# A change to a kernel

A Trainium2 kernel in raw Bass. Each change is traced through the code before it is run; then its result is given, and at the end why.

## The inputs

From the reference program:

~~~python
D_MODEL = 1024
BATCH = 1
SEQ = 512
DEPTH = 1
D_MIX = D_MODEL
N_GROUPS = 4
GROUP_W = D_MIX // N_GROUPS
A_HEADS = 4
A_QK_DIM = GROUP_W // A_HEADS // 2
A_V_DIM = 2 * A_QK_DIM
B_HEADS = 4
B_HEAD_DIM = GROUP_W // B_HEADS
MOBA_BLOCK = 256
MOBA_TOPK = 3
C_HEADS = 4
C_V_DIM = GROUP_W // C_HEADS
C_K_DIM = C_V_DIM // 2
GLA_RANK = 16
GLA_TAU = 16.0
GLA_CHUNK = 64
D_WIDTH = GROUP_W
D_BLOCKS = 4
D_BLOCK_DIM = D_WIDTH // D_BLOCKS
CONV_W = 4
LRU_C = 8.0
N_EXPERTS = 32
TOP_K = 4
D_FF = D_MODEL
SWIGLU_ALPHA = 1.702
SWIGLU_LIMIT = 7.0
MOE_BLOCK = 128
Q_BLOCK = 128
EPS = 1e-6
A_Q = A_HEADS * 2 * A_QK_DIM
A_K = A_HEADS * 2 * A_QK_DIM
A_V = A_HEADS * A_V_DIM
B_Q = GROUP_W
B_K = GROUP_W
B_V = GROUP_W
C_Q = C_HEADS * C_K_DIM
C_K = C_HEADS * C_K_DIM
C_V = C_HEADS * C_V_DIM
C_G = GLA_RANK
C_R = C_HEADS * C_V_DIM
D_X = D_WIDTH
D_G = D_WIDTH
D_IN = A_Q + A_K + A_V + B_Q + B_K + B_V + C_Q + C_K + C_V + C_G + C_R + D_X + D_G
DEPTH_2 = 2
NSA_HEADS = 8
N_SELECT = 16
def setup_inputs(seed=0):
    out = dict(first_inputs(seed))
    for name, value in second_inputs(seed + 1).items():
        if name != "x":
            out[name + "_2"] = value
    return out
def setup_inputs(seed=0):
    import zlib
    import numpy as np
    out = dict(_drawn_inputs(seed))
    spreads = {}
    factors = {'a_q_gain': 6.613,
     'a_k_gain': 6.739,
     'a_lam_q1': 2.844,
     'a_lam_k1': 4.531,
     'a_lam_q2': 200.0,
     'b_q_gain': 8.0,
     'b_k_gain': 8.0,
     'c_b_g': 6.244,
     'c_out_gain': 6.771,
     'd_b_a': 8.0,
     'd_b_x': 8.0,
     'router_b': 4.732,
     'exp_b_up': 8.0,
     'exp_b_down': 8.0,
     'cmp_pos_k_2': 7.894,
     'mla_q_norm_2': 8.0,
     'mla_kv_norm_2': 3.315,
     'nsa_out_norm_2': 4.198,
     'mla_out_norm_2': 4.234,
     'mlp_norm_2': 2.885}
    for name, (base, spread) in spreads.items():
        noise = np.random.default_rng([zlib.crc32(name.encode()), seed]).standard_normal(out[name].shape)
        drawn = base * np.exp(spread * noise) if base else spread * noise
        out[name] = __import__('jax').numpy.asarray(drawn.astype(out[name].dtype))
    for name, factor in factors.items():
        out[name] = (out[name] * factor).astype(out[name].dtype)
    return out
~~~

## The kernel

This version passes the check below. Parts that the changes do not touch are left out, as marked.

~~~python
import math
from contextlib import ExitStack, contextmanager
import numpy as np
import concourse.bass as bass
from concourse import mybir
F32 = mybir.dt.float32
BF16 = mybir.dt.bfloat16
F32R = mybir.dt.float32r
I32 = mybir.dt.int32
U32 = mybir.dt.uint32
ALU = mybir.AluOpType
ACT = mybir.ActivationFunctionType
X = mybir.AxisListType.X
P = 128
S = 512
NT = S // P
D = 1024
# ... lines 18 to 20 left out
COL = 512
# ... lines 22 to 33 left out
NE, TOPK, FF = 32, 4, 1024
BR = 64
MAXB = S * TOPK // BR + NE
# ... lines 37 to 41 left out
H2, G2, R2, DK2 = 8, 2, 4, 64
CB, CS, CHID = 32, 16, 256
NCMP = S // CS - 1
CPAD = 32
# ... lines 46 to 49 left out
    def __init__(self, mm, m, n, evac, eng, chunk=None, finish=None, needs=None):
        self.mm, self.m, self.n, self.evac, self.eng, self.chunk = mm, m, n, evac, eng, chunk
# ... lines 52 to 57 left out
class Chain:
    def __init__(self, engine, sem):
        self.engine, self.sem, self.n = engine, sem, 0
    def __call__(self, instruction):
        self.n += 1
        instruction.then_inc(self.sem, 1)
        self.engine.wait_ge(self.sem, self.n)
# ... lines 65 to 73 left out
    out["iota"] = np.tile(np.arange(P, dtype=f32), (P, 1))
    out["place_no"] = (1 + TOPK * tok.reshape(NT, P).T[:, :, None] + np.arange(TOPK)).reshape(P, NT * TOPK).astype(f32)
    out["spare_no"] = (1 + TOPK * S + p[:, None] % BR).astype(f32)
    out["row_no"] = np.tile((p % BR).astype(f32), (P, 1))
# ... lines 78 to 84 left out
        inv = (1.0 / (np.float32(10000.0) ** (np.arange(0, dim, 2, dtype=f32) / np.float32(dim)))).astype(f32)
# ... lines 86 to 120 left out
NARROW = 256
# ... lines 122 to 126 left out
    _, parts = k.plan[n]
# ... lines 128 to 132 left out
def load_chunks(k, sp, last_key):
    limit = k.chunk_no[last_key] + SLOTS if last_key is not None else SLOTS - 1
    while k.next_load <= min(limit, k.load_end):
        n = k.next_load
        if n >= SLOTS:
            sp.wait_ge(k.groups_done, k.last_group[n - SLOTS])
        base = (n % SLOTS) * SLOT
        for off, size, src, width in k.plan[n][1]:
            sp.dma_start(k.ring[:, base + off:base + off + size].rearrange("p (k n) -> p k n", n=width),
                         src).then_inc(k.ring_loaded[n % SLOTS], 16)
        k.next_load += 1
# ... lines 144 to 156 left out
        bank = [ctx.enter_context(nc.psum_tensor(f"{name}_bank{i}", [P, COL], F32)) for i in range(banks)]
        block = ctx.enter_context(nc.Block())
        @block.sync
        def _(sp):
            if last_key is not None:
                load_chunks(k, sp, last_key)
# ... lines 163 to 184 left out
        def _(act):
            evacuate(act, "act")
        @block.vector
        def _(dve):
            evacuate(dve, "dve")
# ... lines 190 to 198 left out
    at = k.w_split[:, k.split_no[key] % 2, :, 0:w.shape[1] * w.shape[2]].rearrange("p s (k n) -> p s k n", n=w.shape[2])
# ... lines 200 to 215 left out
        bank = [ctx.enter_context(nc.psum_tensor(f"{name}_bank{i}", [P, COL], F32)) for i in range(banks)]
        block = ctx.enter_context(nc.Block())
# ... lines 218 to 221 left out
        def _(sp):
            load_chunks(k, sp, last_key)
# ... lines 224 to 266 left out
        def _(act):
            def split(c):
                (w,), halves = chunk_view(k, chunks[c]), split_chunk(k, chunks[c])
                wait_chunk(k, act, chunks[c])
                if c >= 2:
                    act.wait_ge(k.groups_done, k.last_group[k.chunk_no[chunks[c - 2]]])
                for _, at in pieces(c):
                    nc.scalar.activation(halves.hi[:, at], w[:, at], ACT.Copy).then_inc(hi_made, 1)
            work(act, "act", split)
        @block.vector
        def _(dve):
            def split(c):
                (w,), halves = chunk_view(k, chunks[c]), split_chunk(k, chunks[c])
                for piece, at in pieces(c):
                    dve.wait_ge(hi_made, piece + 1)
                    nc.vector.tensor_tensor(halves.lo[:, at], w[:, at], halves.hi[:, at].bitcast(F32), ALU.subtract).then_inc(lo_made, 1)
            work(dve, "dve", split)
def copy_to(k, dst, scale=None, bias=None):
# ... lines 285 to 305 left out
        turned = nc.alloc_semaphore(f"{name}_turned")
        taken = [nc.alloc_semaphore(f"{name}_taken_{e}") for e in ("act", "dve")]
        bank = [ctx.enter_context(nc.psum_tensor(f"{name}_bank{i}", [P, COL], F32)) for i in range(4)]
        block = ctx.enter_context(nc.Block())
        @block.sync
        def _(sp):
            if last_key is not None:
                load_chunks(k, sp, last_key)
        @block.tensor
        def _(pe):
            for n, (src, _, _, _) in enumerate(blocks):
                if n >= 4:
                    pe.wait_ge(taken[n % 2], (n - 4) // 2 + 1)
                w = src[0].shape[-1] if len(src[0].shape) == 2 else src[0].shape[1] * src[0].shape[2]
                for t in range(NT):
                    tr = nc.tensor.transpose(bank[n % 4][:w, t * P:(t + 1) * P], src[t], k.ident[:])
                tr.then_inc(turned, 1)
# ... lines 323 to 331 left out
        def _(act):
            take(act, 0)
        @block.vector
        def _(dve):
            take(dve, 1)
# ... lines 337 to 339 left out
        turned, hi_made, lo_made = (nc.alloc_semaphore(f"{name}_{s}") for s in ("turned", "hi_made", "lo_made"))
        bank = [ctx.enter_context(nc.psum_tensor(f"{name}_bank{i}", [P, COL], F32)) for i in range(8)]
        block = ctx.enter_context(nc.Block())
        sources = [(src, dst, 1.0) for src, dst in ready] + [(bank[n][:], dst, factor) for n, (_, dst, factor) in enumerate(blocks)]
        @block.tensor
        def _(pe):
            for n, (src, _, _) in enumerate(blocks):
                for t in range(NT):
                    tr = nc.tensor.transpose(bank[n][:, t * P:(t + 1) * P], src[t], k.ident[:])
                tr.then_inc(turned, 1)
        @block.scalar
        def _(act):
            for n, (src, dst, factor) in enumerate(sources):
                if n >= len(ready):
                    act.wait_ge(turned, n - len(ready) + 1)
                nc.scalar.activation(dst.hi, src, ACT.Copy, scale=factor).then_inc(hi_made, 1)
        @block.vector
        def _(dve):
            for n, (src, dst, factor) in enumerate(sources):
                dve.wait_ge(hi_made, n + 1)
                nc.vector.scalar_tensor_tensor(dst.lo, src, factor, dst.hi.bitcast(F32), ALU.mult, ALU.subtract).then_inc(lo_made, 1)
# ... lines 361 to 363 left out
        squared, summed, rooted, step = (nc.alloc_semaphore(f"{name}_{s}") for s in ("squared", "summed", "rooted", "step"))
        most = max(v.shape[1] * v.shape[2] * v.shape[3] for v, _ in groups)
        sq = ctx.enter_context(nc.sbuf_tensor(f"{name}_sq", [P, 2, most], F32))
        count = [v.shape[1] * v.shape[2] for v, _ in groups]
        at = [sum(count[:i]) for i in range(len(groups) + 1)]
        ss, rms, inv = (ctx.enter_context(nc.sbuf_tensor(f"{name}_{s}", [P, at[-1]], F32)) for s in ("ss", "rms", "inv"))
        block = ctx.enter_context(nc.Block())
# ... lines 371 to 378 left out
        def _(act):
            for i, (v, _) in enumerate(groups):
                if i >= 2:
                    act.wait_ge(summed, i - 1)
                nc.scalar.activation(square_of(i), v, ACT.Square).then_inc(squared, 1)
            for w, span in zip(widths, spans):
                c = slice(at[span[0]], at[span[-1] + 1])
                act.wait_ge(summed, span[-1] + 1)
                nc.scalar.activation(rms[:, c], ss[:, c], ACT.Sqrt, bias=k.eps[:], scale=1.0 / w).then_inc(rooted, 1)
# ... lines 388 to 406 left out
    n_parts, per = len(parts), w // P
    with ExitStack() as ctx:
        squared, rooted, inverted, scaled = (nc.alloc_semaphore(f"{name}_{s}") for s in ("squared", "rooted", "inverted", "scaled"))
        turned, taken, lo_taken = (nc.alloc_semaphore(f"{name}_{s}") for s in ("turned", "taken", "lo_taken"))
# ... lines 411 to 415 left out
        inv = ctx.enter_context(nc.sbuf_tensor(f"{name}_inv", [P, NT * n_parts], F32))
        bank = [ctx.enter_context(nc.psum_tensor(f"{name}_bank{i}", [P, COL], F32)) for i in range(ND)]
        block = ctx.enter_context(nc.Block())
        rows = [(t, i) for t in range(NT) for i in range(n_parts)]
# ... lines 420 to 423 left out
        def _(sp):
            if store is not None:
                for t in range(NT):
                    sp.wait_ge(scaled, t + 1)
                    sp.dma_start(store[t * P:(t + 1) * P, :], parts[0][1][:, t, :]).then_inc(stored, 16)
                sp.wait_ge(stored, 16 * NT)
# ... lines 430 to 488 left out
        def _(pe):
            for n, (t, i) in enumerate(rows if dst is not None else []):
                pe.wait_ge(scaled, n + 1)
                for j in range(per):
                    tr = nc.tensor.transpose(bank[i * per + j][:, t * P:(t + 1) * P], parts[i][1][:, t, j * P:(j + 1) * P], k.ident[:])
                    if t == NT - 1:
                        tr.then_inc(turned, 1)
def columns_of(src, c0, w):
    return [src[:, t, c0:c0 + w] for t in range(NT)]
def attention_stage(k, name, steps, scale, pair, lam=None, gated=False, last_key=None):
# ... lines 499 to 502 left out
        def sem(s):
            return nc.alloc_semaphore(f"{name}_{s}")
        def sb(s, shape):
            return ctx.enter_context(nc.sbuf_tensor(f"{name}_{s}", shape, F32))
        scores_ready, bias_ready, exp_ready = sem("scores"), sem("bias"), sem("exp")
        weights_ready, turned = sem("weights"), sem("turned")
        taken_act, taken_dve, values_ready, out_taken = sem("taken_act"), sem("taken_dve"), sem("values"), sem("out")
        step_dve, inverted = sem("step"), sem("inverted")
# ... lines 511 to 513 left out
        top = sb("top", [P, 2, maps])
        neg = sb("neg", [P, 2, maps])
        total = sb("total", [P, 4, maps])
        inv = sb("inv", [P, 4, maps])
        lam_inv = sb("lam_inv", [P, 2, 1]) if pair else None
        sc = [ctx.enter_context(nc.psum_tensor(f"{name}_s{b}", [P, maps, COL], F32)) for b in range(2)]
        tr = [ctx.enter_context(nc.psum_tensor(f"{name}_t{b}", [P, COL], F32)) for b in range(2)]
        ov = [ctx.enter_context(nc.psum_tensor(f"{name}_o{b}", [P, COL], F32)) for b in range(2)]
        block = ctx.enter_context(nc.Block())
        n_steps = len(steps)
        @block.sync
        def _(sp):
            if last_key is not None:
                load_chunks(k, sp, last_key)
        @block.tensor
        def _(pe):
            def scores(n):
                st, b = steps[n], n % 2
                nk = P * (st.i + 1)
                if n >= 2:
                    pe.wait_ge(exp_ready, maps * (n - 1))
                for m in range(maps):
                    nc.tensor.matmul(sc[b][:, m, 0:nk], st.q[m], st.k[m][:, 0:nk], start=True, stop=False)
                for m in range(maps):
                    mm = nc.tensor.matmul(sc[b][:, m, nk - P:nk], k.ident_half[:], k.causal_half[:], start=False, stop=True)
                mm.then_inc(scores_ready, 1)
# ... lines 540 to 670 left out
        def sb(s, shape):
            return ctx.enter_context(nc.sbuf_tensor(s, shape, F32))
        def sem(s):
            return nc.alloc_semaphore(s)
# ... lines 675 to 677 left out
        loaded = {e: sem(f"small_{e}_loaded") for e in ("sp", "act")}
# ... lines 679 to 681 left out
        taken = {e: sem(f"mod_taken_{e}") for e in ("act", "dve")}
        turned, step = sem("mod_turned"), sem("mod_step")
        bank = [ctx.enter_context(nc.psum_tensor(f"mod_bank{i}", [P, COL], F32)) for i in range(4)]
        turn_bank = ctx.enter_context(nc.psum_tensor("mod_turn_bank", [P, COL], F32))
        block = ctx.enter_context(nc.Block())
# ... lines 687 to 711 left out
        def _(pool):
            run(pool, "pool")
            pool.wait_ge(loaded["pool"], 16 * len(share["pool"]))
# ... lines 715 to 750 left out
        def _(act):
            run(act, "act")
            act.wait_ge(c_loaded, 32)
            nc.scalar.activation(cond[:], c_col[:], ACT.Silu).then_inc(activated, 1)
            take(act, "act", 0, lambda dst, src: nc.scalar.activation(dst, src, ACT.Copy))
            act.wait_ge(loaded["act"], 16 * len(share["act"]))
# ... lines 757 to 782 left out
    def feature_major(n, lo, dst, rows=P):
        w = split_chunk(k, ("in1", n))
        mm = [(w[:, j, lo:lo + P], k.hT[:, j, :]) for j in range(ND)]
# ... lines 786 to 799 left out
def lambda_stage(k):
    nc = k.nc
    with ExitStack() as ctx:
        dots = nc.alloc_semaphore("lam_dots")
        raised = nc.alloc_semaphore("lam_raised")
        step = nc.alloc_semaphore("lam_step")
# ... lines 806 to 808 left out
        block = ctx.enter_context(nc.Block())
        @block.vector
        def _(dve):
            chain = Chain(dve, step)
            chain(nc.vector.tensor_tensor(prod[:], k.lam_q[:], k.lam_k[:], ALU.mult))
            nc.vector.tensor_reduce(dot[:], prod[:], X, ALU.add).then_inc(dots, 1)
            dve.wait_ge(raised, 1)
            chain(nc.vector.tensor_tensor(k.lam[:], e[:, 0:1], e[:, 1:2], ALU.subtract))
            chain(nc.vector.tensor_scalar(k.lam[:], k.lam[:], LAM_INIT, None, ALU.add))
        @block.scalar
        def _(act):
            act.wait_ge(dots, 1)
            nc.scalar.activation(e[:], dot[:], ACT.Exp).then_inc(raised, 1)
def gla_stages(k, tok, fm, glow, a):
    nc = k.nc
    qs = C_DK ** -0.5
    with ExitStack() as ctx:
        def sb(s, shape):
            return ctx.enter_context(nc.sbuf_tensor(f"gla_{s}", shape, F32))
# ... lines 828 to 832 left out
        with ExitStack() as inner:
            def sem(s):
                return nc.alloc_semaphore(f"gla_{s}")
            soft, cum, raised, zeroed, step, astep = sem("soft"), sem("cum"), sem("raised"), sem("zeroed"), sem("step"), sem("astep")
# ... lines 837 to 840 left out
            def _(pool):
                nc.gpsimd.memset(qsub[:], 0.0).then_inc(zeroed, 1)
                nc.gpsimd.memset(k.gla_state[:], 0.0).then_inc(zeroed, 1)
# ... lines 844 to 885 left out
        with ExitStack() as inner:
            def sem(s):
                return nc.alloc_semaphore(f"gla2_{s}")
# ... lines 889 to 892 left out
            spread, raised, keys, att_ready, masked, turned, copied, state_ready, updated, out_ready, out_taken, step = (
# ... lines 894 to 902 left out
            def _(act):
                for t in range(NT):
                    act.wait_ge(spread, t + 1)
                    nc.scalar.activation(ksub[:, t % 2], ksub[:, t % 2], ACT.Exp, scale=-1.0).then_inc(raised, 1)
            @block.vector
            def _(dve):
# ... lines 909 to 917 left out
                for t in range(NT):
# ... lines 919 to 927 left out
                    for h in range(C_HEADS):
                        last = nc.vector.tensor_tensor(
# ... lines 930 to 942 left out
                    for h in range(C_HEADS):
                        r, e = slice(h * C_DK, (h + 1) * C_DK), slice(h * C_DV, (h + 1) * C_DV)
                        last = nc.vector.scalar_tensor_tensor(k.gla_state[r, e], k.gla_state[r, e], k.gla_tile_decay[r, t:t + 1],
# ... lines 946 to 974 left out
def gla_gate_stage(k, tok):
    nc = k.nc
    with ExitStack() as ctx:
        opened = nc.alloc_semaphore("gla_opened")
        scaled = nc.alloc_semaphore("gla_scaled")
        r = ctx.enter_context(nc.sbuf_tensor("gla_silu", [P, NT, 256], F32))
        block = ctx.enter_context(nc.Block())
        @block.scalar
        def _(act):
            nc.scalar.activation(r[:], tok[:, :, CR:CR + 256], ACT.Silu).then_inc(opened, 1)
        @block.vector
        def _(dve):
            dve.wait_ge(opened, 1)
            nc.vector.tensor_tensor(tok[:, :, OUT_C:OUT_C + 256], tok[:, :, OUT_C:OUT_C + 256], r[:], ALU.mult).then_inc(scaled, 1)
def lru_stages(k, dxg):
    nc = k.nc
    with ExitStack() as ctx:
        def sb(s, shape):
            return ctx.enter_context(nc.sbuf_tensor(f"lru_{s}", shape, F32))
        xc, gates = sb("xc", [P, 2, S]), sb("gates", [P, 2, 2, S])
# ... lines 995 to 998 left out
            def _(dve):
                chain = Chain(dve, step)
                for j in range(2):
                    chain(nc.vector.tensor_scalar(xc[:, j, :], dxg[:, j, :], k.conv_w[:, CONV_W - 1, j:j + 1],
                                                  k.conv_b[:, j:j + 1], ALU.mult, ALU.add))
                    for back in range(1, CONV_W):
                        chain(nc.vector.scalar_tensor_tensor(xc[:, j, back:], dxg[:, j, :S - back],
                                                             k.conv_w[:, CONV_W - 1 - back, j:j + 1], xc[:, j, back:],
                                                             ALU.mult, ALU.add))
# ... lines 1008 to 1010 left out
        with ExitStack() as inner:
            def sem(s):
                return nc.alloc_semaphore(f"lru_{s}")
# ... lines 1014 to 1034 left out
            def _(dve):
# ... lines 1036 to 1039 left out
                for j in range(2):
                    last = nc.vector.tensor_scalar(la[:, j, :], gates[:, 0, j, :], lam[:, j:j + 1], None, ALU.mult)
# ... lines 1042 to 1076 left out
def part1(k, a):
# ... lines 1078 to 1080 left out
    with ExitStack() as ctx:
        tok = ctx.enter_context(nc.sbuf_tensor("tok1", [P, NT, 2048], F32))
# ... lines 1083 to 1085 left out
        with split_hT(k, "hT_in1"):
            with nc.sbuf_tensor("xn1", [P, NT, D], F32) as xn:
                norm_turn_stage(k, "norm1", [(k.x, xn, k.scale1, k.shift1)], k.hT)
            with nc.sbuf_tensor("in1_w", narrow, F32R) as k.w_split:
                project1_stage(k, tok, fm, glow, dxg)
        lru_stages(k, dxg)
        with nc.sbuf_tensor("qk1", [P, 8, S], F32) as qk:
# ... lines 1093 to 1121 left out
        with split_hT(k, "hT_out1"):
# ... lines 1123 to 1125 left out
            with nc.sbuf_tensor("out1_w", narrow, F32R) as k.w_split, nc.sbuf_tensor("gated", [P, NARROW], F32) as k.gated:
                out_stage(k, "out1", [("out1", n) for n in range(D // NARROW)], NARROW, k.mod[:, 0, :])
def second_norm_stages(k, h2_dram):
    nc = k.nc
    with nc.sbuf_tensor("h2", [P, NT, D], F32) as h2:
        norm_turn_stage(k, "norm2", [(k.x, h2, None, None)], k.hT, gain=k.mod[:, 2, :], shift_row=k.mod[:, 1, :], store=h2_dram)
def route_stages(k, a):
    nc = k.nc
    with ExitStack() as ctx:
        def sb(s, shape, dt=F32):
            return ctx.enter_context(nc.sbuf_tensor(f"route_{s}", shape, dt))
        def sem(s):
            return nc.alloc_semaphore(f"route_{s}")
# ... lines 1139 to 1152 left out
        row_f, blk_f = sb("row_f", [P, NT * TOPK]), sb("blk_f", [P, NT * TOPK])
        row_hot, blk_hot = sb("row_hot", [P, NT * TOPK, P]), sb("blk_hot", [P, NT * TOPK, MAXB + 1])
        step, logits_ready, masked, ranked, scaled, raised, rows_ready, lists_ready = (
            sem(s) for s in ("step", "logits", "masked", "ranked", "scaled", "raised", "rows", "lists"))
        l_bank, r_bank, c_bank, t_bank = ps("l_bank"), ps("r_bank"), ps("c_bank"), ps("t_bank")
        block = ctx.enter_context(nc.Block())
        @block.sync
        def _(sp):
            for c in range(CHUNKS):
                sp.dma_start(k.expert_chunk(c, 0), expert_source(a, 0, c)).then_inc(k.expert_loaded[c], 16)
        @block.tensor
        def _(pe):
# ... lines 1165 to 1172 left out
                for s in range(t + 1):
                    nc.tensor.matmul(r_bank[:, t * NE:(t + 1) * NE], k.upper_strict[:] if s == t else k.ones[:], mask[:, s, :],
                                     start=(s == 0), stop=(s == t))
# ... lines 1176 to 1183 stand in the diff
        def _(act):
            act.wait_ge(scaled, 1)
            nc.scalar.activation(e[:], e[:], ACT.Exp).then_inc(raised, 1)
        @block.vector
        def _(dve):
            chain = Chain(dve, step)
# ... lines 1190 to 1194 left out
            nc.vector.tensor_tensor(e[:], best[:, :, 0:TOPK], best[:, :, 0:1].to_broadcast([P, NT, TOPK]), ALU.subtract).then_inc(scaled, 1)
            chain(nc.vector.tensor_copy(ids[:], best_id[:, :, 0:TOPK]))
            for t in range(NT):
                chain(nc.vector.tensor_tensor(hot[:, t], k.iota[:, 0:NE].unsqueeze(1).to_broadcast([P, TOPK, NE]),
                                              ids[:, t, :].unsqueeze(2).to_broadcast([P, TOPK, NE]), ALU.is_equal))
            nc.vector.tensor_reduce(mask[:], hot[:].rearrange("p t k e -> p t e k"), X, ALU.add).then_inc(masked, 1)
            dve.wait_ge(raised, 1)
# ... lines 1202 to 1207 left out
            for n in range(1, S // BR):
                chain(nc.vector.scalar_tensor_tensor(blocks[:], count[:], float(n * BR), blocks[:], ALU.is_gt, ALU.add))
            chain(nc.vector.tensor_tensor_scan(ends[:], k.ones[:, 0:NE], blocks[:], 0.0, ALU.mult, ALU.add))
            chain(nc.vector.tensor_tensor(start[:], ends[:], blocks[:], ALU.subtract))
# ... lines 1212 to 1214 left out
            chain(nc.vector.tensor_tensor(place[:], r_bank[:, 0:NT * NE].rearrange("p (t e) -> p t e", e=NE),
                                          start[:].unsqueeze(1).to_broadcast([P, NT, NE]), ALU.add))
            for t in range(NT):
                chain(nc.vector.tensor_tensor(prod[:, t], hot[:, t], place[:, t, :].unsqueeze(1).to_broadcast([P, TOPK, NE]), ALU.mult))
            chain(nc.vector.tensor_reduce(dest[:], prod[:], X, ALU.add))
            chain(nc.vector.tensor_copy(dest_i[:], dest[:].rearrange("p t k -> p (t k)")))
            chain(nc.vector.tensor_single_scalar(row_i[:], dest_i[:], BR - 1, ALU.bitwise_and))
            chain(nc.vector.tensor_single_scalar(blk_i[:], dest_i[:], int(math.log2(BR)), ALU.arith_shift_right))
# ... lines 1223 to 1234 stand in the diff
            chain(nc.vector.scalar_tensor_tensor(spare[:], spare[:], -1.0, number[:], ALU.add, ALU.add))
            chain(nc.vector.tensor_scalar(spare[:], spare[:], 2.0, k.half_no[:], ALU.mult, ALU.add))
            chain(nc.vector.tensor_copy(k.row_place[:], spare[:]))
            chain(nc.vector.tensor_scalar(number[:], number[:], -1.0, 0.0, ALU.add, ALU.max))
# ... lines 1239 to 1241 left out
            chain(nc.vector.tensor_scalar(number[:], number[:], 2.0, k.half_no[:], ALU.mult, ALU.add))
# ... lines 1243 to 1252 left out
def expert_stage(k, a, h2_dram, y_dram):
    nc = k.nc
    halves = [slice(BR * h, BR * h + BR) for h in range(2)]
    with ExitStack() as ctx:
        def sem(s):
            return nc.alloc_semaphore(f"moe_{s}")
        def sb(s, shape, dt=F32):
            return ctx.enter_context(nc.sbuf_tensor(f"moe_{s}", shape, dt))
# ... lines 1261 to 1264 left out
        loaded = k.expert_loaded
        rows, y = k.hT[:, 0, :], k.hT[:, 1, :]
        rowsT, hidT = (k.hT[:, n, :].rearrange("p (j r) -> p j r", r=P) for n in (2, 3))
        gate, lin, sig, hid = (k.hT[:, n, :].rearrange("p (h n) -> p h n", n=UNITS) for n in range(4, 8))
        index, place = sb("index", [P, 1], U32), sb("place", [P, 1], U32)
# ... lines 1270 to 1277 left out
        y_ready, y_free, step = sem("y_ready"), sem("y_free"), sem("step")
# ... lines 1279 to 1281 left out
        block = ctx.enter_context(nc.Block())
# ... lines 1283 to 1289 left out
        def _(sp):
# ... lines 1291 to 1294 left out
            def load(e, u):
                sp.wait_ge(bias_spread, e * 2)
                load_bias(e)
                last_but_one, last = first_block(sp, e - 1), first_block(sp, e)
# ... lines 1299 to 1344 left out
        def _(pe):
            def turn_rows():
                for j in range(4):
                    tr = nc.tensor.transpose(turn_r[:, j * P:(j + 1) * P], rows[:, j * P:(j + 1) * P], k.ident[:])
# ... lines 1349 to 1357 left out
            def turn_hidden(b, half):
                pe.wait_ge(hid_ready, b * 2 + (half + 1))
                pe.wait_ge(hid_taken, b * 2 + (half + 1))
                for j in range(2):
                    tr = nc.tensor.transpose(turn_h[half][:, j * P:(j + 1) * P], hid[:, half, j * P:(j + 1) * P], k.ident[:])
# ... lines 1363 to 1391 left out
        def _(act):
# ... lines 1393 to 1397 left out
            with act.Fori(0, NE) as e:
                with act.Fori(first_block(act, e), first_block(act, e + 1)) as b:
# ... lines 1400 to 1402 left out
                    for half in range(2):
# ... lines 1404 to 1407 left out
                        nc.scalar.activation(hidT[:, 2 * half:2 * half + 2, :], turn_h[half][:, 0:2 * P].rearrange("p (j r) -> p j r", r=P),
                                             ACT.Copy).then_inc(hid_taken, 1)
        @block.vector
        def _(dve):
            dve.nop().then_inc(up_taken, 4)
            nc.vector.memset(y, 0.0).then_inc(y_ready, 1)
            with dve.Fori(0, NE) as e:
                dve.wait_ge(bias_spread, e * 2 + 2)
                with dve.Fori(first_block(dve, e), first_block(dve, e + 1)) as b:
                    for half in range(2):
                        g, l = gate[:, half], lin[:, half]
                        dve.wait_ge(chunk_done, b * CHUNKS + (CHUNKS + 2 * half + 1))
                        nc.vector.tensor_tensor(g, up[2 * half][:, 0:UNITS], bias[:, half * UNITS:(half + 1) * UNITS], ALU.add).then_inc(up_taken, 1)
# ... lines 1421 to 1423 left out
                        nc.vector.tensor_tensor(l, up[2 * half + 1][:, 0:UNITS], bias[:, COL + half * UNITS:COL + (half + 1) * UNITS], ALU.add).then_inc(up_taken, 1)
# ... lines 1425 to 1429 left out
                        nc.vector.scalar_tensor_tensor(hid[:, half], l, 1.0, g, ALU.add, ALU.mult).then_inc(hid_ready, 1)
                    dve.wait_ge(chunk_done, b * CHUNKS + (CHUNKS + 6))
                    dve.wait_ge(y_free, b + 1)
                    nc.vector.tensor_tensor(y, down[:], bias[:, 2 * COL:], ALU.add).then_inc(y_ready, 1)
# ... lines 1434 to 1468 stand in the diff
        step = {e: nc.alloc_semaphore(f"{name}_{e}_step") for e in ("dve", "pool")}
        rot = [ctx.enter_context(nc.sbuf_tensor(f"{name}_rot{i}", list(v.shape), F32)) for i, (_, v, _) in enumerate(spans)]
        block = ctx.enter_context(nc.Block())
        def turn(eng, ops, e):
            mine = [(v, dst, r) for (engine, v, dst), r in zip(spans, rot) if engine == e]
            done = 0
            for v, _, r in mine:
                shape, half = list(v.shape), v.shape[3] // 2
                c, s = (x[:].unsqueeze(2).to_broadcast(shape) for x in (cos, sin))
                ops.tensor_tensor(r[:, :, :, 0:half], v[:, :, :, half:], s[:, :, :, 0:half], ALU.mult).then_inc(step[e], 1)
                ops.tensor_tensor(r[:, :, :, half:], v[:, :, :, 0:half], s[:, :, :, half:], ALU.mult).then_inc(step[e], 1)
                done += 2
                eng.wait_ge(step[e], done)
# ... lines 1482 to 1491 left out
        def _(dve):
            turn(dve, nc.vector, "dve")
        @block.gpsimd
        def _(pool):
            turn(pool, nc.gpsimd, "pool")
# ... lines 1497 to 1516 left out
def compress_stage(k, l, tok, kcmp, vbd):
    nc = k.nc
    half, last = CB // 4, k.n_groups + 1
# ... lines 1520 to 1522 left out
    with ExitStack() as ctx:
        def sb(s, shape):
            return ctx.enter_context(nc.sbuf_tensor(f"cmp{l}_{s}", shape, F32))
        def sem(s):
            return nc.alloc_semaphore(f"cmp{l}_{s}")
# ... lines 1528 to 1534 left out
        w2k, w2v = sb("w2k", [P, 2, 2, DK2]), sb("w2v", [P, 2, DK2])
        turned, paired, placed, zeroed, small_loaded = sem("turned"), sem("paired"), sem("placed"), sem("zeroed"), sem("small_loaded")
        gains_loaded = sem("gains_loaded")
        activated, hid_turned, spread, made, step = sem("activated"), sem("hid_turned"), sem("spread"), sem("made"), sem("step")
        bank = [ps(f"t{i}", COL) for i in range(2)]
        h_bank, ht_bank, k_bank = ps("h", COL), ps("ht", COL), ps("k", COL)
        v_bank = [ps(f"v{g}", COL) for g in range(G2)]
        w1 = [chunk_view(k, ("cmp", l, kv))[0] for kv in "kv"]
        block = ctx.enter_context(nc.Block())
        @block.sync
        def _(sp):
            for i, kv in enumerate("kv"):
                sp.dma_start(pos[:, i, :], k.a[f"cmp_pos_{kv}_2"][l].rearrange("(u a) d -> (a d) u", a=2),
                             allow_slow_non_contiguous=True).then_inc(small_loaded, 16)
            for copy in range(2):
                sp.dma_start(w2k[:, :, copy, :], k.a["cmp_w2_k_2"][l].rearrange("(k p) n -> p k n", p=P)).then_inc(small_loaded, 16)
            sp.dma_start(w2v[:], k.a["cmp_w2_v_2"][l].rearrange("(k p) n -> p k n", p=P)).then_inc(small_loaded, 16)
            load_chunks(k, sp, ("cmp", l, "v"))
            if l == 0:
                sp.dma_start(k.final_row[:], row(k.a["final_norm_2"])).then_inc(gains_loaded, 16)
                sp.wait_ge(gains_loaded, 16)
        @block.gpsimd
        def _(pool):
            for i in range(2):
                nc.gpsimd.memset(x[i][:, half:, G2 * CPAD - 1:], 0.0).then_inc(zeroed, 1)
            nc.gpsimd.memset(vbd[:], 0.0).then_inc(zeroed, 1)
        @block.tensor
        def _(pe):
            for i, c0 in enumerate((KC, VC)):
                for t in range(NT):
                    tr = nc.tensor.transpose(bank[i][:, t * P:(t + 1) * P], tok[:, t, c0:c0 + P], k.ident[:])
                tr.then_inc(turned, 1)
# ... lines 1567 to 1575 left out
            for m in range(2):
                tr = nc.tensor.transpose(ht_bank[:, m * P:(m + 1) * P], hid[:, m * P:(m + 1) * P], k.ident[:])
            tr.then_inc(hid_turned, 1)
# ... lines 1579 to 1589 left out
        def _(act):
            act.wait_ge(k.groups_done, last)
            nc.scalar.activation(hid[:], h_bank[:, 0:CHID], ACT.Silu).then_inc(activated, 1)
            act.wait_ge(made, 1)
            for g in range(G2):
                nc.scalar.activation(kcmp[64 * g:64 * g + 64, :], k_bank[64 * g:64 * g + 64, g * CPAD:(g + 1) * CPAD], ACT.Copy)
        @block.vector
        def _(dve):
# ... lines 1598 to 1605 left out
            for i in range(2):
                dve.wait_ge(paired, 4 * (i + 1))
                for late in range(2):
                    n = G2 * CPAD - late
                    nc.vector.tensor_tensor(x[i][:, late * half:(late + 1) * half, 0:n],
                                            pair[i][:, late * half:].rearrange("p (n u) -> p u n", u=half),
                                            pos[:, i, late * half:(late + 1) * half].unsqueeze(2).to_broadcast([P, half, n]), ALU.add).then_inc(placed, 1)
# ... lines 1613 to 1615 left out
            for g in range(G2):
                for m in range(2):
                    nc.vector.tensor_copy(hid4[:, m, g], turned_hid[:, m, 1, g * CPAD:(g + 1) * CPAD].unsqueeze(1).to_broadcast([P, R2, CPAD])).then_inc(spread, 1)
            dve.wait_ge(zeroed, 3)
            for g in range(G2):
                dve.wait_ge(made, 2 + g)
                for r in range(R2):
                    nc.vector.tensor_copy(vbd[32 * r:32 * r + 32, g, 64 * r:64 * r + 64], v_bank[g][32 * r:32 * r + 32, 0:DK2])
def compressed_attention_stage(k, l, qT, kcmp, vbd, gates, o):
    nc = k.nc
    scale = DK2 ** -0.5
    with ExitStack() as ctx:
        def sem(s):
# ... lines 1629 to 1700 stand in the diff
        def sb(s, shape):
            return ctx.enter_context(nc.sbuf_tensor(f"nsa{l}_{s}", shape, F32))
        gates = sb("gates", [P, NT, H2, 3])
        qT = sb("qT", [P, R2, S])
        ksT = sb("ksT", [P, 2, S])
        kcmp, vbd = sb("kcmp", [P, CPAD]), sb("vbd", [P, G2, 256])
        with ExitStack() as inner:
            opened = nc.alloc_semaphore(f"nsa{l}_opened")
            block = inner.enter_context(nc.Block())
            @block.scalar
            def _(act):
                nc.scalar.activation(gates[:].rearrange("p t h n -> p t (h n)"), tok[:, :, GA:GA + 24], ACT.Sigmoid).then_inc(opened, 1)
        with nc.sbuf_tensor(f"nsa{l}_q", [P, NT, R2, G2, DK2], F32) as q:
# ... lines 1714 to 1736 left out
def mla_stages(k, l, tok):
    nc = k.nc
    OUT = H2 * DQ
    with ExitStack() as ctx:
        def sb(s, shape):
            return ctx.enter_context(nc.sbuf_tensor(f"mla{l}_{s}", shape, F32))
        qT = sb("qT", [DQ, H2, S])
# ... lines 1744 to 1747 left out
        with nc.sbuf_tensor(f"mla{l}_lat", [P, 3, S], F32) as lat:
# ... lines 1749 to 1777 left out
def mlp_stage(k, l):
    nc = k.nc
    quarter = FF2 // 4 // P
    with nc.sbuf_tensor(f"mlp{l}_u_hi", [P, quarter, S], F32R) as u_hi, nc.sbuf_tensor(f"mlp{l}_u_lo", [P, quarter, S], F32R) as u_lo, \
            nc.sbuf_tensor(f"mlp{l}_relu", [P, 2, S], F32) as relu:
# ... lines 1783 to 1832 left out
        self.nc, self.a, self.ctx = nc, a, ctx
# ... lines 1834 to 1841 left out
        for n, (_, parts) in enumerate(self.plan):
            count[n % SLOTS] += 16 * len(parts)
            self.loaded_at.append(count[n % SLOTS])
    def sb(self, name, shape, dt=F32):
        return self.ctx.enter_context(self.nc.sbuf_tensor(name, shape, dt))
# ... lines 1847 to 1864 left out
def row(v):
    return v.partition_broadcast(P)
def build(nc, a, out):
    h2_dram = nc.dram_tensor("h2_rows", [S, D], F32).ap()
    y_dram = nc.dram_tensor("expert_rows", [S * TOPK + P, D], F32).ap()
# ... lines 1870 to 1875 left out
        k.ident, k.causal_bias = k.constant("ident"), k.constant("causal_bias")
        k.ident_half, k.causal_half = k.sb("ident_half", [P, P], BF16), k.sb("causal_half", [P, P], BF16)
        k.cmp_mask = k.constant("cmp_mask")
        k.cmp_bias = k.constant("cmp_bias")
# ... lines 1880 to 1920 left out
            k.mod = k.sb("mod", [P, 4, D])
# ... lines 1922 to 1925 left out
            k.gates = k.sb("gates", [P, NT, TOPK])
# ... lines 1927 to 1955 left out
~~~

## The check

Each version is built for the chip and then run in the instruction-level simulator with its race detector on. The run must end, and the outputs must be finite and agree with the reference within bounds. A version can fail by a data race, a semaphore race, a deadlock, NaN or inf, wrong values, a read of memory that it has not written, or a refusal by the build. The simulator fills memory that was never written with NaN and refuses most reads of bytes that still belong to an earlier tile.

## Change 1, to the kernel above

~~~diff
--- before.py
+++ after.py
@@ -1176,8 +1176,8 @@
             for s in range(NT):
                 mm = nc.tensor.matmul(c_bank[:, 0:NE], k.ones[:], mask[:, s, :], start=(s == 0), stop=(s == NT - 1))
             mm.then_inc(ranked, 1)
-            pe.wait_ge(rows_ready, 1)
             for n in range(NT * TOPK):
+                pe.wait_ge(rows_ready, 2 * n + 2)
                 mm = nc.tensor.matmul(t_bank[:, 0:MAXB + 1], row_hot[:, n, :], blk_hot[:, n, :], start=(n == 0), stop=(n == NT * TOPK - 1))
             mm.then_inc(lists_ready, 1)
         @block.scalar
@@ -1223,12 +1223,9 @@
             chain(nc.vector.tensor_copy(row_f[:], row_i[:]))
             chain(nc.vector.tensor_copy(blk_f[:], blk_i[:]))
             for n in range(NT * TOPK):
-                chain(nc.vector.tensor_scalar(row_hot[:, n, :], k.row_no[:], row_f[:, n:n + 1], None, ALU.is_equal))
-                last = nc.vector.tensor_scalar(blk_hot[:, n, :], k.iota[:, 0:MAXB + 1], blk_f[:, n:n + 1], k.place_no[:, n:n + 1],
-                                               ALU.is_equal, ALU.mult)
-                if n < NT * TOPK - 1:
-                    chain(last)
-            last.then_inc(rows_ready, 1)
+                nc.vector.tensor_scalar(row_hot[:, n, :], k.row_no[:], row_f[:, n:n + 1], None, ALU.is_equal).then_inc(rows_ready, 1)
+                nc.vector.tensor_scalar(blk_hot[:, n, :], k.iota[:, 0:MAXB + 1], blk_f[:, n:n + 1], k.place_no[:, n:n + 1],
+                                        ALU.is_equal, ALU.mult).then_inc(rows_ready, 1)
             dve.wait_ge(lists_ready, 1)
             chain(nc.vector.tensor_copy(number[:], t_bank[:, 0:MAXB + 1]))
             chain(nc.vector.tensor_scalar(spare[:], number[:], 0.0, k.spare_no[:], ALU.is_equal, ALU.mult))
@@ -1434,35 +1431,38 @@
 def combine_stage(k, y_dram):
     nc = k.nc
     with ExitStack() as ctx:
-        rows = ctx.enter_context(nc.sbuf_tensor("combine_rows", [P, 2, TOPK, D], F32))
-        acc = ctx.enter_context(nc.sbuf_tensor("combine_sum", [P, D], F32))
-        loaded = [nc.alloc_semaphore(f"combine_loaded{b}") for b in range(2)]
-        summed = nc.alloc_semaphore("combine_summed")
-        step = nc.alloc_semaphore("combine_step")
+        rows = ctx.enter_context(nc.sbuf_tensor("combine_rows", [P, NT, TOPK, D], F32))
+        acc = ctx.enter_context(nc.sbuf_tensor("combine_sum", [P, NT, D], F32))
+        loaded = [nc.alloc_semaphore(f"combine_loaded{t}") for t in range(NT)]
+        begun, added, summed, scaled = (nc.alloc_semaphore(f"combine_{s}") for s in ("begun", "added", "summed", "scaled"))
         block = ctx.enter_context(nc.Block())
         @block.sync
         def _(sp):
+            for t in range(NT):
+                sp.dma_start(rows[:, t], y_dram[t * P * TOPK:(t + 1) * P * TOPK, :].rearrange("(p k) d -> p k d", k=TOPK)).then_inc(loaded[t], 16)
             k.load_end = len(k.plan) - 1
+            load_chunks(k, sp, ("out1", D // NARROW - 1))
+        @block.scalar
+        def _(act):
             for t in range(NT):
-                if t == 2:
-                    load_chunks(k, sp, ("out1", D // NARROW - 1))
-                if t >= 2:
-                    sp.wait_ge(summed, t - 1)
-                sp.dma_start(rows[:, t % 2], y_dram[t * P * TOPK:(t + 1) * P * TOPK, :].rearrange("(p k) d -> p k d", k=TOPK)).then_inc(loaded[t % 2], 16)
+                act.wait_ge(loaded[t], 16)
+                nc.scalar.activation(acc[:, t, :], rows[:, t, 0, :], ACT.Copy, scale=k.gates[:, t, 0:1]).then_inc(begun, 1)
         @block.vector
         def _(dve):
-            chain = Chain(dve, step)
             for t in range(NT):
-                dve.wait_ge(loaded[t % 2], 16 * (t // 2 + 1))
-                chain(nc.vector.tensor_scalar(acc[:], rows[:, t % 2, 0, :], k.gates[:, t, 0:1], None, ALU.mult))
+                dve.wait_ge(begun, t + 1)
                 for j in range(1, TOPK):
-                    last = nc.vector.scalar_tensor_tensor(acc[:], rows[:, t % 2, j, :], k.gates[:, t, j:j + 1], acc[:], ALU.mult, ALU.add)
-                    if j < TOPK - 1:
-                        chain(last)
-                last.then_inc(summed, 1)
-                dve.wait_ge(summed, t + 1)
-                chain(nc.vector.tensor_tensor(acc[:], acc[:], k.mod[:, 3, :], ALU.mult))
-                chain(nc.vector.tensor_tensor(k.x[:, t, :], k.x[:, t, :], acc[:], ALU.add))
+                    if j >= 2:
+                        dve.wait_ge(added, (TOPK - 2) * t + j - 1)
+                    nc.vector.scalar_tensor_tensor(acc[:, t, :], rows[:, t, j, :], k.gates[:, t, j:j + 1], acc[:, t, :], ALU.mult,
+                                                   ALU.add).then_inc(added if j < TOPK - 1 else summed, 1)
+        @block.gpsimd
+        def _(pool):
+            for t in range(NT):
+                pool.wait_ge(summed, t + 1)
+                nc.gpsimd.tensor_tensor(acc[:, t, :], acc[:, t, :], k.mod[:, 3, :], ALU.mult).then_inc(scaled, 1)
+                pool.wait_ge(scaled, t + 1)
+                nc.gpsimd.tensor_tensor(k.x[:, t, :], k.x[:, t, :], acc[:, t, :], ALU.add)
 def rope_stage(k, name, spans, cos, sin):
     nc = k.nc
     with ExitStack() as ctx:
@@ -1629,72 +1629,67 @@
             return nc.alloc_semaphore(f"ca{l}_{s}")
         def sb(s, shape):
             return ctx.enter_context(nc.sbuf_tensor(f"ca{l}_{s}", shape, F32))
-        scored, shifted, raised, weighed, turned, taken, valued, done, step = (
-            sem(s) for s in ("scored", "shifted", "raised", "weighed", "turned", "taken", "valued", "done", "step"))
-        s = sb("s", [P, 2, H2, CPAD])
-        top, inv = sb("top", [P, H2]), sb("inv", [P, 2, H2])
-        pT = sb("pT", [P, 2, G2, P])
-        sc = [ctx.enter_context(nc.psum_tensor(f"ca{l}_s{i}", [P, G2, COL], F32)) for i in range(2)]
-        tr = [ctx.enter_context(nc.psum_tensor(f"ca{l}_t{i}", [P, COL], F32)) for i in range(2)]
-        ov = [ctx.enter_context(nc.psum_tensor(f"ca{l}_o{i}", [P, COL], F32)) for i in range(2)]
+        scored, shifted, raised, weighed, turned, taken, valued, step = (
+            sem(s) for s in ("scored", "shifted", "raised", "weighed", "turned", "taken", "valued", "step"))
+        s = [sb(f"s{g}", [P, NT, R2, CPAD]) for g in range(G2)]
+        top, inv = sb("top", [P, G2, NT, R2]), sb("inv", [P, G2, NT, R2])
+        pT = sb("pT", [P, G2, S])
+        sc = [ctx.enter_context(nc.psum_tensor(f"ca{l}_scores{i}", [P, COL], F32)) for i in range(G2)]
+        tr = [ctx.enter_context(nc.psum_tensor(f"ca{l}_turned{i}", [P, COL], F32)) for i in range(G2)]
+        ov = ctx.enter_context(nc.psum_tensor(f"ca{l}_o", [P, NT, COL], F32))
         block = ctx.enter_context(nc.Block())
+        def by_tile(bank):
+            return bank[:].rearrange("p (t r n) -> p t r n", t=NT, n=CPAD)
         @block.tensor
         def _(pe):
-            def scores(t):
-                if t >= 2:
-                    pe.wait_ge(shifted, t - 1)
-                for g in range(G2):
-                    for r in range(R2):
-                        mm = nc.tensor.matmul(sc[t % 2][:, g, r * CPAD:(r + 1) * CPAD], qT[64 * g:64 * g + 64, r, t * P:(t + 1) * P],
+            for t in range(NT):
+                for r in range(R2):
+                    for g in range(G2):
+                        mm = nc.tensor.matmul(sc[g][:, (t * R2 + r) * CPAD:(t * R2 + r + 1) * CPAD], qT[64 * g:64 * g + 64, r, t * P:(t + 1) * P],
                                               kcmp[64 * g:64 * g + 64, :], start=True, stop=True)
-                mm.then_inc(scored, 1)
-            scores(0)
-            for t in range(NT):
-                if t + 1 < NT:
-                    scores(t + 1)
-                pe.wait_ge(weighed, t + 1)
-                if t >= 2:
-                    pe.wait_ge(done, t - 1)
-                for g in range(G2):
-                    x = nc.tensor.transpose(tr[t % 2][:, g * P:(g + 1) * P], s[:, t % 2, g * R2:(g + 1) * R2, :].rearrange("p r n -> p (r n)"), k.ident[:])
+            mm.then_inc(scored, 1)
+            for g in range(G2):
+                pe.wait_ge(weighed, g + 1)
+                for t in range(NT):
+                    x = nc.tensor.transpose(tr[g][:, t * P:(t + 1) * P], s[g][:, t].rearrange("p r n -> p (r n)"), k.ident[:])
                 x.then_inc(turned, 1)
-                pe.wait_ge(taken, t + 1)
-                for g in range(G2):
-                    mm = nc.tensor.matmul(ov[t % 2][:, g * 256:(g + 1) * 256], pT[:, t % 2, g, :], vbd[:, g, :], start=True, stop=True)
+            for g in range(G2):
+                pe.wait_ge(taken, g + 1)
+                for t in range(NT):
+                    mm = nc.tensor.matmul(ov[:, t, g * 256:(g + 1) * 256], pT[:, g, t * P:(t + 1) * P], vbd[:, g, :], start=True, stop=True)
                 mm.then_inc(valued, 1)
         @block.scalar
         def _(act):
-            for t in range(NT):
-                act.wait_ge(shifted, t + 1)
-                nc.scalar.activation(s[:, t % 2], s[:, t % 2], ACT.Exp).then_inc(raised, 1)
-                act.wait_ge(turned, t + 1)
-                if t >= 2:
-                    act.wait_ge(valued, t - 1)
-                nc.scalar.activation(pT[:, t % 2].rearrange("p g n -> p (g n)"), tr[t % 2][:, 0:G2 * P], ACT.Copy).then_inc(taken, 1)
+            for g in range(G2):
+                act.wait_ge(shifted, g + 1)
+                nc.scalar.activation(s[g][:], s[g][:], ACT.Exp).then_inc(raised, 1)
+            for g in range(G2):
+                act.wait_ge(turned, g + 1)
+                nc.scalar.activation(pT[:, g, :], tr[g][:], ACT.Copy).then_inc(taken, 1)
         @block.vector
         def _(dve):
             chain = Chain(dve, step)
-            for t in range(NT):
-                b = t % 2
-                dve.wait_ge(scored, t + 1)
-                if t >= 2:
-                    dve.wait_ge(turned, t - 1)
-                for g in range(G2):
-                    chain(nc.vector.scalar_tensor_tensor(
-                        s[:, b, g * R2:(g + 1) * R2, :], sc[b][:, g, 0:R2 * CPAD].rearrange("p (r n) -> p r n", n=CPAD), scale,
-                        k.cmp_bias[:, t, :].unsqueeze(1).to_broadcast([P, R2, CPAD]), ALU.mult, ALU.add))
-                chain(nc.vector.tensor_reduce(top[:], s[:, b], X, ALU.max))
-                nc.vector.tensor_tensor(s[:, b], s[:, b], top[:].unsqueeze(2).to_broadcast([P, H2, CPAD]), ALU.subtract).then_inc(shifted, 1)
-                dve.wait_ge(raised, t + 1)
-                nc.vector.tensor_tensor(s[:, b], s[:, b], k.cmp_mask[:, t, :].unsqueeze(1).to_broadcast([P, H2, CPAD]), ALU.mult).then_inc(weighed, 1)
-                dve.wait_ge(weighed, t + 1)
-                chain(nc.vector.tensor_reduce(inv[:, b, :], s[:, b], X, ALU.add))
-                chain(nc.vector.tensor_scalar(inv[:, b, :], inv[:, b, :], 1e-30, None, ALU.max))
-                chain(nc.vector.reciprocal(inv[:, b, :], inv[:, b, :]))
-                chain(nc.vector.tensor_tensor(inv[:, b, :], inv[:, b, :], gates[:, t, :, 0], ALU.mult))
-                dve.wait_ge(valued, t + 1)
-                nc.vector.tensor_tensor(o[:, t, :].rearrange("p (h d) -> p h d", d=DK2), ov[b][:, :].rearrange("p (h d) -> p h d", d=DK2),
-                                        inv[:, b, :].unsqueeze(2).to_broadcast([P, H2, DK2]), ALU.mult).then_inc(done, 1)
+            dve.wait_ge(scored, 1)
+            for g in range(G2):
+                shape = [P, NT, R2, CPAD]
+                chain(nc.vector.scalar_tensor_tensor(s[g][:], by_tile(sc[g]), scale, k.cmp_bias[:].unsqueeze(2).to_broadcast(shape), ALU.mult, ALU.add))
+                chain(nc.vector.tensor_reduce(top[:, g], s[g][:], X, ALU.max))
+                nc.vector.tensor_tensor(s[g][:], s[g][:], top[:, g].unsqueeze(3).to_broadcast(shape), ALU.subtract).then_inc(shifted, 1)
+            for g in range(G2):
+                dve.wait_ge(raised, g + 1)
+                nc.vector.tensor_tensor(s[g][:], s[g][:], k.cmp_mask[:].unsqueeze(2).to_broadcast(shape), ALU.mult).then_inc(weighed, 1)
+            for g in range(G2):
+                dve.wait_ge(weighed, g + 1)
+                chain(nc.vector.tensor_reduce(inv[:, g], s[g][:], X, ALU.add))
+            chain(nc.vector.tensor_scalar(inv[:], inv[:], 1e-30, None, ALU.max))
+            chain(nc.vector.reciprocal(inv[:], inv[:]))
+            for g in range(G2):
+                chain(nc.vector.tensor_tensor(inv[:, g], inv[:, g], gates[:, :, g * R2:(g + 1) * R2, 0], ALU.mult))
+            for g in range(G2):
+                c = slice(g * 256, (g + 1) * 256)
+                dve.wait_ge(valued, g + 1)
+                nc.vector.tensor_tensor(o[:, :, c].rearrange("p t (r d) -> p t r d", d=DK2), ov[:, :, c].rearrange("p t (r d) -> p t r d", d=DK2),
+                                        inv[:, g].unsqueeze(3).to_broadcast([P, NT, R2, DK2]), ALU.mult)
 def nsa_stages(k, l, tok, o):
     nc = k.nc
     with ExitStack() as ctx:
~~~

### Trace

1. The diff, in order.
   - Route, PE: the single `rows_ready` wait becomes one per trip of the `t_bank` loop.
   - Route, DVE: `row_hot`/`blk_hot` writes lose their `step` chain, and each increments `rows_ready`.
   - Combine: `rows` grows to `[P, NT, TOPK, D]` and `acc` to `[P, NT, D]`. There is one `loaded` semaphore per t, and new `begun`, `added` and `scaled`. Work is split over ACT, DVE and Pool, and `load_chunks` follows all four loads.
   - Compressed attention: processing goes per group g rather than per tile t. `s[g]`, `top`, `inv` and `pT` are reshaped. PSUM is now `sc[0..1]`, `tr[0..1]` and one `ov [P, NT, COL]`. `done` is gone.

2. Route counts. NT * TOPK = 16, so DVE makes 32 increments. PE trip n=0 waits for 2, n=7 for 16, n=15 for 32. Increment 2n+1 belongs to `row_hot[:, n]` and 2n+2 to `blk_hot[:, n]`. Can another increment stand in for them? All come from DVE, whose queue the Trainium skill (TensorE page) calls strict FIFO, and each is attached to its producing instruction. The value 2n+2 therefore covers both operands.

3. Route neighbours. `row_f` and `blk_f` are written under `chain`, so both are complete before the loop. Loop instructions write distinct slices and read only constants and those two. The next DVE instruction reads `t_bank` after `lists_ready`, which follows the last matmul. The accumulation has `start=(n == 0)` only and one group, so waits between its matmuls change nothing. The hunk holds.

4. Combine loads. `rows[:, t]` receives 128 partitions of 4 × 1024 from 512 DRAM rows, each on its own semaphore. ACT waits for the full 16, so no shared count can be filled by another DMA. No slot is reused, which makes the removed `summed` wait on SP unnecessary.

5. ACT in combine. `activation(acc[:, t, :], rows[:, t, 0, :], ACT.Copy, scale=k.gates[:, t, 0:1])` takes a `[P, 1]` pointer scale, which ScalarE accepts as scale. `k.gates` belongs to the route stage, and the old code read it at the same point. The value is gate × row, as before.

6. DVE in combine, t=0: j=1 waits for `begun` 1 and makes `added` 1. j=2 waits for 2·0+1 = 1 and makes `added` 2. j=3 waits for 2 and makes `summed` 1. t=2: j=1 makes `added` 5, j=2 waits for 5, j=3 waits for 6 and makes `summed` 3. t=3: the waits are 7 and 8, and `summed` reaches 4. Each read-after-write on `acc[:, t]` has a wait. DVE reads `rows[:, t, j]` only after `begun`, which itself followed `loaded[t]` at 16.

7. Pool in combine. t=0 waits for `summed` 1, multiplies, waits for `scaled` 1 and adds into `k.x[:, 0]`. t=3 uses 4 and 4. All operands are SBUF float32, legal on GpSimd. The last add has no increment, so its order with the next stage rests on the end of the `Block`. `compress_stage` ends its ACT work on `kcmp` in the same form, and that output is consumed by a later block.

8. Combine space. `rows` goes from 32 to 64 KiB and `acc` from 4 to 16 KiB, 44 KiB more per partition. The ring's `SLOTS` and `SLOT` are in omitted lines, so the total cannot be formed. A refusal for space remains an unclosed possibility.

9. Attention shapes. `s[g]` is 4·4·32 = 512 floats, matching the 512 columns of `sc[g]`. The column offset (t·4+r)·32 runs from 0 to 480. `by_tile` gives `[P, 4, 4, 32]`, and the biases `k.cmp_bias[:]` and `k.cmp_mask[:]`, `[P, NT, CPAD]` with an added axis 2, broadcast to it. `inv[:, g]` is `[P, NT, R2]`, as is `gates[:, :, 4g:4g+4, 0]`. After transposing, partition r·32+n fits the block-diagonal `vbd[:, g, :]`, giving columns r·64+d. Values are right.

10. PSUM space: `sc` takes 2 banks, `tr` 2 and `ov` 4, since each `ov[:, t]` is 2 KiB. That makes exactly 8, the same as the old 4 + 2 + 2.

11. Score and turn phases. The score matmuls for g=0 and g=1 use different row groups but write different banks, `sc[0]` and `sc[1]`. DVE reads them only after `scored`, incremented by the last of 32 matmuls. PE may fill `tr[1]` while ACT copies `tr[0]`; those are different banks. ACT's Exp on `s[g]` follows `shifted` g+1, the mask follows `raised` g+1, and the transposes follow `weighed` g+1. DVE's reduction and PE's transpose both only read `s[g]`. No fault is found up to here.

12. Value phase: may PE and DVE meet in a bank of `ov`? PE, g=0: `pe.wait_ge(taken, 1)`, then four matmuls into `ov[:, t, 0:256]`, banks t=0..3, and `valued` becomes 1. PE, g=1: `pe.wait_ge(taken, 2)`, then four matmuls into `ov[:, t, 256:512]`, the same four banks, and `valued` becomes 2. DVE, g=0: `dve.wait_ge(valued, g + 1)` waits for 1, then one `tensor_tensor` reads `ov[:, :, 0:256]` in all four banks on all partitions.

13. What could order that read against PE's g=1 writes? PE's only condition is `taken` 2, which comes from ACT's copy of `tr[1]`; ACT does not depend on DVE's output step. DVE's g=0 read needs only `valued` 1. The old code waited once per tile, when both groups of `ov[t % 2]` were written, and `done` guarded the bank's reuse. Here neither order is imposed. The columns are disjoint, but the Trainium skill (PSUM page) says TensorE writes and VectorE reads on one bank and quadrant collide even at disjoint columns, and asks for guarding by bank.

14. Can the overlap really occur? ACT copies `tr[1]` straight after `tr[0]` if PE has turned it, so `taken` 2 may be present by the time PE finishes its g=0 matmuls. PE then enters g=1 at once. DVE's remaining work before `valued` is two reductions and a few 32-element operations. The four g=1 writes and the g=0 read are released by nearly the same event, so overlap is probable.

15. Waits for deadlock: PE needs `weighed` 1 and 2, both issued by DVE before it waits on `valued`; ACT needs `turned` 1 and 2 after both Exps. No cycle exists.

16. Weighing. Route and combine trace clean apart from an unformed space total. The attention stage leaves DVE's g=0 read of `ov` unordered against PE's g=1 writes in the same four banks, on every schedule. The forecast is a PSUM bank conflict reported as a data race; a build refusal for space would come earlier but nothing printed supports it.

Verdict before the run: it fails with a data race (chance of passing: 10 in 100).

### Result

The version was refused by the build.

~~~text
AssertionError: scalar_tensor_tensor: in1 lowers to [[128, 128], [32, 4], [0, 4], [1, 32]], which has 3 free dimensions of more than one element; the compiler back end takes at most two besides the partition dimension (contiguous dimensions merge: slice or rearrange the operand so that they do, or issue one scalar_tensor_tensor per outer index) (the compiler back end: "ScalarTensorTensor instruction requires 2D or 3D inputs")
  line 1817, in layer: nsa_stages(k, l, tok, o)
  line 1718, in nsa_stages: compressed_attention_stage(k, l, qT, kcmp, vbd, gates, o)
  line 1669, in compressed_attention_stage: @block.vector
  line 1675, in _: chain(nc.vector.scalar_tensor_tensor(s[g][:], by_tile(sc[g]), scale, k.cmp_bias[:].unsqueeze(2).to_broadcast(shape), ALU.mult, ALU.add))
~~~

## Trying a fix

The build refuses the `scalar_tensor_tensor` into `s[g][:]`. Its in1 is `k.cmp_bias[:].unsqueeze(2).to_broadcast(shape)`: after the partition pair [128, 128] come t [32, 4], r [0, 4] and n [1, 32]. The zero step keeps r from merging with either neighbour, so three free dimensions remain where two are allowed. Change 1 set this off by dropping the per-tile bias; step 9 checked only shapes. One instruction per t leaves r and n. Looping over r would also fit, but t restores the old bias operand and keeps processing per group. The mask's `tensor_tensor` has the same pattern, a form `turn` already uses; combine's `scalar_tensor_tensor` has one free dimension. Separately, the `ov` overlap of steps 12 to 14 is closed by waiting for both groups.

~~~diff
--- before.py
+++ after.py
@@ -1673,5 +1673,7 @@
             for g in range(G2):
                 shape = [P, NT, R2, CPAD]
-                chain(nc.vector.scalar_tensor_tensor(s[g][:], by_tile(sc[g]), scale, k.cmp_bias[:].unsqueeze(2).to_broadcast(shape), ALU.mult, ALU.add))
+                for t in range(NT):
+                    chain(nc.vector.scalar_tensor_tensor(s[g][:, t], by_tile(sc[g])[:, t], scale,
+                                                         k.cmp_bias[:, t, :].unsqueeze(1).to_broadcast([P, R2, CPAD]), ALU.mult, ALU.add))
                 chain(nc.vector.tensor_reduce(top[:, g], s[g][:], X, ALU.max))
                 nc.vector.tensor_tensor(s[g][:], s[g][:], top[:, g].unsqueeze(3).to_broadcast(shape), ALU.subtract).then_inc(shifted, 1)
@@ -1688,5 +1690,5 @@
             for g in range(G2):
                 c = slice(g * 256, (g + 1) * 256)
-                dve.wait_ge(valued, g + 1)
+                dve.wait_ge(valued, G2)
                 nc.vector.tensor_tensor(o[:, :, c].rearrange("p t (r d) -> p t r d", d=DK2), ov[:, :, c].rearrange("p t (r d) -> p t r d", d=DK2),
                                         inv[:, g].unsqueeze(3).to_broadcast([P, NT, R2, DK2]), ALU.mult)
~~~

Each bias operand now has two free dimensions, and `chain` counts the four instructions per group itself, so the reduction still follows every write. Waiting for `valued` 2 puts all eight value matmuls before either `ov` read; PE needs nothing from DVE after `weighed` 2, so no cycle arises. No tensor grows. The remaining risk is a fault hidden by the refusal: an operand limit on a later instruction, or a race in combine. Chance of passing: 85 in 100.

The patched version passed the check.

The pass, not repeated on a chip, confirms that the per-t calls cure the refusal and that the build accepts the mask's `tensor_tensor`. It does not prove the wait for `G2`, which no run tested alone; that wait gives up the overlap of the g=0 output with the g=1 value matmuls. `chain` also waits between four writes to separate slices, more order than needed. The per-group form remains.

## Why change 1 failed

The build takes at most two free dimensions of more than one element in an input of a `scalar_tensor_tensor`, counted after contiguous dimensions merge; it comes from the message, which states it for that instruction only. A step of 0 between two dimensions stops them from merging, though the shape still broadcasts correctly. Before the change, the loop over t kept the tile dimension out of the bias operand.

On a chip. The build refuses this version, so no program exists and nothing reaches a chip.

The trace in hindsight. Step 9 had the shapes and values right but never checked the bias as an operand of the instruction that takes it. The removed code showed the safe form, a loop over t with `k.cmp_bias[:, t, :].unsqueeze(1).to_broadcast([P, R2, CPAD])`.

Step 11 then reports no fault up to there, although step 9 had passed over the operand that the build refuses. Step 16 looked for a refusal only in space, and its forecast of a data race did not come about: the build stopped this version before any run. The pass settles the doubt of step 8: the larger combine buffers fit.

The overlap of steps 12 to 14 is real by the printed waits: with `dve.wait_ge(valued, g + 1)`, DVE may read all four banks of `ov` while PE writes them for g=1. The patched version orders the two. The refused build never ran, and no run left that wait as it was, so whether the check reports the overlap is not shown.

To carry over. For a `scalar_tensor_tensor`, write out each input as [step, count] and merge what is contiguous: at most two free dimensions of more than one element may remain. A step-0 dimension in the middle, as when a per-tile instruction is merged over tiles, can leave three.
